# A change to a kernel

A Trainium2 kernel in Tile. Each change is traced through the code before it is run; then its result is given, and at the end why.

## The inputs

From the reference program:

~~~python
D_MODEL = 1024
BATCH = 1
SEQ = 512
DEPTH = 1
N_MEM = 256
A_HEADS = 4
A_HEAD_DIM = 64
A_V_DIM = 2 * A_HEAD_DIM
B_GROUPS = ((128, 1), (512, 4), (2048, 16))
B_HEADS_PER_GROUP = 4
B_HEAD_DIM = 128
C_HEADS = 4
C_HEAD_DIM = 128
N_BRANCHES = 3
BRANCH_WIDTH = 512
D_FF = -(-8 * D_MODEL // (3 * 256)) * 256
Q_BLOCK = 128
EPS = 1e-6
ALIBI_MAX_BIAS = 8.0
A_QK_COLS = A_HEADS * 2 * A_HEAD_DIM
A_V_COLS = A_HEADS * A_V_DIM
B_COLS = len(B_GROUPS) * B_HEADS_PER_GROUP * B_HEAD_DIM
C_Q_COLS = C_HEADS * C_HEAD_DIM
IN_SIZES = (A_QK_COLS, A_QK_COLS, A_V_COLS, B_COLS, B_COLS, B_COLS, C_Q_COLS)
D_IN = sum(IN_SIZES)
DEPTH_2 = 2
CHUNK = 64
D_MIX = D_MODEL
D_A = D_MIX // 2
D_B = D_MIX - D_A
HGRN_KDIM = 128
HGRN_HEADS = D_A // HGRN_KDIM
HGRN_VDIM = D_A // HGRN_HEADS
POOL_WINDOWS = (2, 4, 8, 16)
POOL_GROUPS = len(POOL_WINDOWS)
POOL_CH = D_B // POOL_GROUPS
D_IN_2 = 4 * D_A + D_B
D_FF_2 = ((8 * D_MODEL // 3) + 127) // 128 * 128
XA_HEADS = 4
def setup_inputs(seed=0):
    out = dict(first_inputs(seed))
    for name, value in second_inputs(seed + 1).items():
        if name != "x":
            out[name + "_2"] = value
    return out
def setup_inputs(seed=0):
    import zlib
    import numpy as np
    out = dict(_drawn_inputs(seed))
    spreads = {}
    factors = {'b_gate': 8.0,
     'a_q_norm': 4.396,
     'a_k_norm': 4.758,
     'a_lambda_k1': 8.0,
     'a_lambda_q2': 8.0,
     'a_subln': 4.902,
     'b_q_norm': 8.0,
     'b_k_norm': 8.0,
     'mem_norm': 8.0,
     'c_q_norm': 8.0,
     'c_k_norm': 8.0,
     'norm_ffn': 2.847,
     'xa_norm_2': 5.387,
     'mem_norm_2': 3.686,
     'ffn2_norm_2': 4.833}
    for name, (base, spread) in spreads.items():
        noise = np.random.default_rng([zlib.crc32(name.encode()), seed]).standard_normal(out[name].shape)
        drawn = base * np.exp(spread * noise) if base else spread * noise
        out[name] = __import__('jax').numpy.asarray(drawn.astype(out[name].dtype))
    for name, factor in factors.items():
        out[name] = (out[name] * factor).astype(out[name].dtype)
    return out
~~~

## The kernel

This version passes the check below. Parts that the changes do not touch are left out, as marked.

~~~python
from contextlib import ExitStack
import numpy as np
import concourse.bass as bass
import concourse.tile as tile
from concourse import mybir
F32 = mybir.dt.float32
F32R = mybir.dt.float32r
U32 = mybir.dt.uint32
I32 = mybir.dt.int32
U8 = mybir.dt.uint8
AF = mybir.ActivationFunctionType
ALU = mybir.AluOpType
AX = mybir.AxisListType
T, D, F, M = 512, 1024, 2816, 256
FT = F // 128
EPS = 1e-6
NEG = -1.0e30
FGROUPS = ((0, 8), (8, 8), (16, 6))
POOLW = (2, 4, 8, 16)
COLS = [
    ("norm_mix", 8), ("mem_norm", 8), ("norm_ffn", 8), ("b_gate", 24),
    ("a_q_norm", 1), ("a_k_norm", 1), ("a_subln", 1), ("b_q_norm", 1), ("b_k_norm", 1),
# ... lines 23 to 27 left out
COL = {}
NCOL = 0
# ... lines 30 to 32 left out
def wstat(w):
    k, m = w.shape
    return np.ascontiguousarray(
        w.reshape(k // 128, 128, m // 128, 128).transpose(2, 1, 0, 3)
    ).reshape(m // 128, 128, k)
def wmov(w):
    k, m = w.shape
    return np.ascontiguousarray(w.reshape(k // 128, 128, m).transpose(1, 0, 2)).reshape(128, -1)
def layout(i):
    a = {}
    perm = np.arange(T).reshape(128, 4).T.reshape(-1)
    x = i["x"][0]
    a["x"] = np.ascontiguousarray(x[perm].T).reshape(8, 128, T)
    a["mem"] = np.ascontiguousarray(i["mem"][0].T).reshape(8, 128, M)
    a["mem2"] = np.ascontiguousarray(i["mem_2"][0].T).reshape(8, 128, M)
    cols = np.zeros((128, NCOL), np.float32)
    for n, w in COLS:
        v = np.asarray(i[n], np.float32).reshape(-1)
        if v.size == 64:
            v = np.concatenate([v, v])
        cols[:, COL[n]:COL[n] + w] = v.reshape(w, 128).T
    a["cols"] = cols
    w = i["w_in"][0]
    aq, ak, av, bq, bk, bv, cq = np.split(w, np.cumsum([512, 512, 512, 1536, 1536, 1536]).tolist(), axis=1)
    units = []
    for h in range(4):
        s = slice(h * 128, h * 128 + 128)
        units.append(wmov(np.concatenate([aq[:, s], ak[:, s], av[:, s]], 1)))
    for j in range(4):
        for g in range(3):
            s = slice(g * 512 + j * 128, g * 512 + j * 128 + 128)
            units.append(wmov(np.concatenate([bq[:, s], bk[:, s], bv[:, s]], 1)))
    a["units"] = np.stack(units)
    a["wcq"] = wmov(cq)
    wm = i["w_mem_kv"][0]
    a["wck"], a["wcv"] = wmov(wm[:, :512]), wmov(wm[:, 512:])
    a["wgate"] = wstat(i["w_gate"][0])
    a["wbranch"] = np.stack([wstat(i["w_branch"][0, g]) for g in range(3)])
    a["wout"] = wstat(i["w_out"][0])
    a["w1"] = np.stack([wstat(i["w_ffn_gate"][0])] + [wstat(i[f"ffn{n}_w1_2"][l]) for l in range(2) for n in (1, 2)])
    a["w3"] = np.stack([wstat(i["w_ffn_up"][0])] + [wstat(i[f"ffn{n}_w3_2"][l]) for l in range(2) for n in (1, 2)])
    a["w2"] = np.stack([wstat(i["w_ffn_down"][0])] + [wstat(i[f"ffn{n}_w2_2"][l]) for l in range(2) for n in (1, 2)])
    wi = i["w_in_2"]
    a["wmix"] = np.stack([wstat(np.concatenate([wi[l][:, :1024], wi[l][:, 1536:]], 1)) for l in range(2)])
    a["wmixi"] = np.stack([wmov(wi[l][:, 1024:1536]) for l in range(2)])
    a["wpool"] = np.ascontiguousarray(i["pool_w_2"].transpose(0, 2, 1, 3)).reshape(2, 128, 512)
    a["wout2"] = np.stack([wstat(i["w_out_2"][l]) for l in range(2)])
    a["xwq"] = np.stack([wstat(i["xa_wq_2"][l]) for l in range(2)])
    a["xwk"] = np.stack([wstat(i["xa_wkv_2"][l][:, :1024]) for l in range(2)])
    a["xwv"] = np.stack([np.stack([wmov(i["xa_wkv_2"][l][:, 1024 + 512 * c:1536 + 512 * c]) for c in range(2)]) for l in range(2)])
    a["xwo"] = np.stack([wstat(i["xa_wo_2"][l]) for l in range(2)])
    a.update(constants())
    return a
def constants():
    s = np.arange(128)
    tok = lambda r, ss: 4 * ss + r
    delta = np.arange(-3, 4)
    dist = np.abs(4 * (s[None, None, :] - s[:, None, None]) + delta[None, :, None]).astype(np.float32)
    dist = dist.reshape(128, 896)
    ba = np.zeros((4, 128, 896), np.float32)
    for h in range(4):
        ba[h] = -(np.float32(2.0 ** (-8.0 * (h + 1) / 4)) * dist)
    bb = np.zeros((4, 128, 896 + 256), np.float32)
    ds = np.abs(s[None, :] - s[:, None])
    sl = np.exp2(-8.0 * np.arange(1, 13, dtype=np.float32) / 12).astype(np.float32)
    for j in range(4):
        bb[j][:, :896] = np.where(dist <= 64, -(sl[j] * dist), np.float32(NEG))
        d4 = (4 * ds).astype(np.float32)
        bb[j][:, 896:1024] = np.where(ds <= 64, -(sl[4 + j] * d4), np.float32(NEG))
        bb[j][:, 1024:] = np.where(ds % 4 == 0, -(sl[8 + j] * d4), np.float32(NEG))
    mk = np.zeros((128, 7, 64), np.float32)
    for n in range(7):
        h = 1 << n
        t = np.arange(128).reshape(-1, 2 * h)[:, h:].reshape(-1)
        m = (s[:, None] // (2 * h) == t[None, :] // (2 * h)) & (s[:, None] % (2 * h) < h)
        mk[:, n] = m
    ci = np.zeros((128, 64), np.float32)
    for j, w in enumerate(POOLW):
        ci[:, j * 16:(j + 1) * 16] = (np.float32(1.0) / np.minimum(np.arange(1, 17), w).astype(np.float32))[None]
    return {
        "bias_a": ba, "bias_b": bb, "masks": mk.reshape(128, 448), "cinv": ci,
        "ident": np.eye(128, dtype=np.float32),
    }
class Job:
    def __init__(self, gen):
        self.gen, self.done, self.res = gen, False, None
    def step(self):
        try:
            return next(self.gen)
        except StopIteration as e:
            self.done, self.res = True, e.value
            return 0.0
class Jobs:
    def __init__(self, tc):
        self.tc, self.queue, self.late, self.tails = tc, [], [], []
        self.due = self.since = 0.0
    def add(self, gen):
        j = Job(gen)
        self.queue.append(j)
        return j
    def defer(self, after, gen):
        j = Job(gen)
        self.late.append([after, j])
        return j
    def step(self):
        if self.late and (self.late[0][0] <= 0 or not self.queue):
            j = self.late.pop(0)[1]
            while not j.done:
                j.step()
            return 0.0
        if not self.queue:
            return None
        j = self.queue[0]
        t = j.step()
        if j.done:
            self.queue.pop(0)
        for l in self.late:
            l[0] -= t
        return t
    def pump(self, us):
        self.due += us
        while self.due > 0:
            t = self.step()
            if t is None:
                self.due = 0.0
                return
            self.due -= t
    def need(self, *jobs):
        for j in jobs:
            while not j.done:
                self.step()
    def tail(self, gen):
        j = Job(gen)
        self.tails.append(j)
        return j
    def step_tails(self):
        if self.tails:
            with self.tc.high_priority(offset=TP):
                self.tails[0].step()
            if self.tails[0].done:
                self.tails.pop(0)
    def finish(self, scale=1.0):
        while self.tails:
            self.step_tails()
            self.pump(scale)
    def weave(self, gen, scale=1.0):
        while True:
            try:
                with self.tc.high_priority(offset=HP):
                    gap = next(gen)
            except StopIteration as e:
                return e.value
            self.since += gap
            if self.since >= 1.0:
                self.since = 0.0
                self.step_tails()
            self.pump(gap * scale)
class Builder:
    def __init__(self, ctx, tc, t, out, dbg=None, plan=None):
        self.tc, self.nc, self.t, self.out, self.dbg = tc, tc.nc, t, out, dbg or {}
        p = lambda name, bufs, **k: ctx.enter_context(tc.tile_pool(name=name, bufs=bufs, **k))
        PS = bass.MemoryType.PSUM
        self.const = p("const", 1)
        self.wpool = p("wpool", 3)
        self.s4 = p("s4", S4)
        self.wk = p("wk", 2)
        self.st = p("st", 4)
        self.jobs = Jobs(tc)
        self.plan, self.used, self.fetched = plan, [], []
        self.keep = p("dram", 1, space=bass.MemoryType.DRAM).tile([2, 8, 128, 512], F32, name="keep")
        self.pmm = p("pmm", NMM, space=PS)
        self.po = p("po", NPO, space=PS)
        self.ps = p("ps", NPS, space=PS)
    def pair(self, name):
        return self.s4.tile([128, 2, 512], F32R, tag="s4", name=name)
    def f4(self, name, shape=(128, 1024)):
        return self.s4.tile(list(shape), F32, tag="s4", name=name)
    def r4(self, name, shape=(128, 1024)):
        return self.s4.tile(list(shape), F32R, tag="s4", name=name)
    def zt(self, name):
        return self.wk.tile([128, 1024], F32, tag="z", name=name, bufs=NZ)
    def ptile(self, name, shape):
        return self.wk.tile(list(shape), F32R, tag="pt", name=name, bufs=NPT)
    def f2(self, name, n=512):
        return self.wk.tile([128, 528], F32, tag="f2", name=name, bufs=NF2)[:, :n]
    def stat(self, name, n=16):
        return self.st.tile([128, n], F32, tag="stat", name=name, bufs=16)
    def astat(self, name):
        return self.st.tile([128, 16], F32, tag="astat", name=name, bufs=8)
    def bank(self, name, n=512):
        return self.pmm.tile([128, n], F32, tag="mm", name=name)
    def sbank(self, name, n=512):
        return self.ps.tile([128, n], F32, tag="ps", name=name)
    def col(self, name, i=0):
        c = COL[name] + i
        return self.cols[:, c:c + 1]
    def split(self, hi, lo, src, scale=None):
        nc = self.nc
        if scale is None:
            nc.scalar.copy(hi, src)
            nc.vector.tensor_tensor(lo, src, hi.bitcast(F32), op=ALU.subtract)
        else:
            nc.scalar.activation(hi, src, AF.Copy, scale=scale)
            nc.vector.scalar_tensor_tensor(lo, src, scale, hi.bitcast(F32), op0=ALU.mult, op1=ALU.subtract)
    def mm3(self, out, ah, al, bh, bl, start, stop):
        mm = self.nc.tensor.matmul
        mm(out, ah, bh, start=start, stop=False)
        mm(out, ah, bl, start=False, stop=False)
        mm(out, al, bh, start=False, stop=stop)
    def wload(self, name, *idx, cols=None):
        key = (name, idx, cols)
        self.used.append(key)
        if self.plan is None:
            return self.wfetch(key)
        n = len(self.used)
        assert self.plan[n - 1] == key
        while len(self.fetched) < min(n + AHEAD, len(self.plan)):
            self.fetched.append(self.wfetch(self.plan[len(self.fetched)]))
        return self.fetched[n - 1]
    def wfetch(self, key):
        name, idx, cols = key
        src = self.t[name]
        for i in idx:
            src = src[i]
        if cols:
            src = src[:, cols[0]:cols[1]]
        n = src.shape[-1]
        raw = self.wpool.tile([128, 1024], F32, tag="wraw", name="wraw", bufs=WRAW)
        hi = self.wpool.tile([128, 1024], F32R, tag="whi", name="whi", bufs=WHL)
        lo = self.wpool.tile([128, 1024], F32R, tag="wlo", name="wlo", bufs=WHL)
        self.nc.sync.dma_start(out=raw[:, :n], in_=src)
        self.split(hi[:, :n], lo[:, :n], raw[:, :n])
        return hi, lo
    def rsqrt(self, y, v, n):
        nc = self.nc
        h = self.stat("rs_h")[:, :n]
        t = self.stat("rs_t")[:, :n]
        nc.vector.tensor_scalar(h, v, -0.5, None, op0=ALU.mult)
        nc.vector.tensor_scalar(y.bitcast(U32), v.bitcast(U32), 1, None, op0=ALU.logical_shift_right)
        nc.vector.tensor_scalar(y.bitcast(I32), y.bitcast(I32), -1, 0x5F3759DF, op0=ALU.mult, op1=ALU.add)
        for _ in range(3):
            nc.vector.tensor_tensor(t, y, y, op=ALU.mult)
            nc.vector.tensor_tensor(t, t, h, op=ALU.mult)
            nc.vector.scalar_tensor_tensor(y, t, 1.5, y, op0=ALU.add, op1=ALU.mult)
    def colsum_rsqrt(self, sq, nt, ones):
        ps = self.sbank("ms")
        self.colsum(ps, 0, sq, nt, ones)
        return self.mean_rsqrt(ps, nt)[:, :nt]
    def colsum(self, ps, c, sq, nt, ones):
        for b in range(nt):
            self.nc.tensor.matmul(ps[:, c + b:c + b + 1], sq[:, b * 128:(b + 1) * 128], ones, start=True, stop=True)
    def mean_rsqrt(self, ps, n):
        v = self.stat("ms_v")[:, :n]
        self.nc.vector.tensor_scalar(v, ps[:, :n], EPS, None, op0=ALU.add)
        r = self.st.tile([128, 8], F32, tag="rt", name="rt", bufs=6)
        self.rsqrt(r[:, :n], v, n)
        return r
    def bcast(self, r, nt):
        nc = self.nc
        ps = self.sbank("bc")
        for b in range(nt):
            nc.tensor.matmul(ps[:, b * 128:(b + 1) * 128], r[:, b:b + 1].to_broadcast([128, 128]), self.ident,
                             start=True, stop=True)
        o = self.wk.tile([128, 512], F32, tag="rb", name="rb", bufs=2)
        nc.scalar.copy(o[:, :nt * 128], ps[:, :nt * 128])
        return o
    def sumsq(self, xs, n, add=None):
        nc = self.nc
        add = add or nc.gpsimd
        acc = self.f2("acc", n)
        for k in range(8):
            if k == 0:
                nc.scalar.activation(acc, xs[k], AF.Square)
            else:
                s = self.f2("sq")[:, :n]
                nc.scalar.activation(s, xs[k], AF.Square)
                add.tensor_tensor(acc, acc, s, op=ALU.add)
        return acc
    def gained(self, xs, norm, off, n=512):
        hs = []
        if n == 512:
            for k in range(8):
                h = self.pair(f"h{k}")
                self.split(h[:, 0], h[:, 1], xs[k], self.col(norm, off + k))
                hs.append((h[:, 0], h[:, 1]))
        else:
            for k in range(0, 8, 2):
                h = self.s4.tile([128, 2, 2, n], F32R, tag="s4", name=f"m{k}")
                for e in range(2):
                    self.split(h[:, e, 0], h[:, e, 1], xs[k + e], self.col(norm, off + k + e))
                    hs.append((h[:, e, 0], h[:, e, 1]))
        return hs
    def prep(self, xs, norm, off=0):
        h = self.gained(xs, norm, off)
        r = self.colsum_rsqrt(self.sumsq(xs, 512), 4, self.onesD)
        return h, r, self.bcast(r, 4)
    def gemm_fm(self, out, w, hs, order=None, base=0, start=True, stop=True):
        order = order or range(len(hs))
        wh, wl = w
        for n, k in enumerate(order):
            s = slice((base + k) * 128, (base + k + 1) * 128)
            self.mm3(out, wh[:, s], wl[:, s], hs[k][0], hs[k][1],
                     start=start and n == 0, stop=stop and n == len(order) - 1)
    def gemm_steps(self, out, w, hs, order=None, **kw):
        order = list(order or range(len(hs)))
        for n, k in enumerate(order):
            if n:
                yield out.shape[-1] * 3 / 2400
            self.gemm_fm(out, w, hs, order=[k], start=n == 0, stop=n == len(order) - 1, **kw)
    def gemm_tm(self, outs, wsrc, n, hs):
        mm = self.nc.tensor.matmul
        step = 2
        for k0 in range(0, 8, step):
            wh, wl = self.wload(*wsrc, cols=(k0 * n, (k0 + step) * n))
            for tt, o in enumerate(outs):
                for k in range(k0, k0 + step):
                    c = slice((k - k0) * n, (k - k0 + 1) * n)
                    ts = slice(tt * 128, tt * 128 + 128)
                    mm(o, hs[k][0][:, ts], wh[:, c], start=k == 0, stop=False)
                    mm(o, hs[k][0][:, ts], wl[:, c], start=False, stop=False)
                    mm(o, hs[k][1][:, ts], wh[:, c], start=False, stop=k == 7)
                yield n * step * 3 / 2400
    def load_x(self):
        xs = self.xtiles("x")
        for k in range(8):
            self.nc.sync.dma_start(out=xs[k], in_=self.t["x"][k])
        return xs
    def xtiles(self, name):
        ts = [self.f4(name, (128, 2, 512)) for _ in range(4)]
        return [ts[k // 2][:, k % 2] for k in range(8)]
    def dump(self, name, aps):
        if name in self.dbg:
            for n, ap in enumerate(aps):
                self.nc.sync.dma_start(out=self.dbg[name][n], in_=ap)
    def setup(self):
        nc, t = self.nc, self.t
        c = self.const
        self.ident = c.tile([128, 128], F32, name="ident")
        self.cols = c.tile([128, NCOL], F32, name="cols")
        nc.scalar.dma_start(out=self.cols, in_=t["cols"])
        nc.scalar.dma_start(out=self.ident, in_=t["ident"])
        self.cinv = c.tile([128, 64], F32, name="cinv")
        self.masks = c.tile([128, 576], U8, name="masks")
        self.ones = c.tile([128, 128], F32, name="ones")
        nc.vector.memset(self.ones, 1.0)
        self.onesD = c.tile([128, 1], F32, name="onesD")
        nc.vector.memset(self.onesD, 1.0 / D)
        self.ones128 = c.tile([128, 1], F32, name="ones128")
        nc.vector.memset(self.ones128, 1.0 / 128)
        self.one = self.ones[:, 0:1]
        d = c.tile([128, 48], F32, name="derived")
        self.gqa, self.gsub, self.gqb, self.gqc, self.nlam = (d[:, n:n + 1] for n in range(5))
        nc.vector.tensor_scalar(self.gqa, self.col("a_q_norm"), 64 ** -0.5, None, op0=ALU.mult)
        nc.vector.tensor_scalar(self.gsub, self.col("a_subln"), 0.8, None, op0=ALU.mult)
        nc.vector.tensor_scalar(self.gqb, self.col("b_q_norm"), 128 ** -0.5, None, op0=ALU.mult)
        nc.vector.tensor_scalar(self.gqc, self.col("c_q_norm"), 128 ** -0.5, None, op0=ALU.mult)
        self.bgh = c.tile([128, 24], F32, name="bgh")
        b = COL["b_gate"]
        nc.vector.tensor_scalar(self.bgh, self.cols[:, b:b + 24], 0.5, None, op0=ALU.mult)
        self.hnh = c.tile([128, 8], F32, name="hnh")
        b = COL["hgrn_norm_2"]
        nc.vector.tensor_scalar(self.hnh, self.cols[:, b:b + 8], 0.5, None, op0=ALU.mult)
        self.d = d
    def setup_lam(self):
        nc, d = self.nc, self.d
        l = COL["a_lambda_q1"]
        pr = d[:64, 8:10]
        nc.vector.tensor_tensor(pr[:, 0:1], self.cols[:64, l:l + 1], self.cols[:64, l + 1:l + 2], op=ALU.mult)
        nc.vector.tensor_tensor(pr[:, 1:2], self.cols[:64, l + 2:l + 3], self.cols[:64, l + 3:l + 4], op=ALU.mult)
        ps = self.sbank("lam")
        nc.tensor.matmul(ps[:, :2], self.ones[:64], pr, start=True, stop=True)
        nc.scalar.activation(d[:, 10:12], ps[:, :2], AF.Exp)
        nc.vector.tensor_scalar(self.nlam, d[:, 10:11], d[:, 11:12], 0.2, op0=ALU.subtract, op1=ALU.add)
        nc.vector.tensor_scalar(self.nlam, self.nlam, -1.0, None, op0=ALU.mult)
    def setup_lb(self):
        nc = self.nc
        nc.scalar.dma_start(out=self.cinv, in_=self.t["cinv"])
        mk = self.f2("mk", 448)
        nc.scalar.dma_start(out=mk, in_=self.t["masks"])
        nc.vector.tensor_copy(self.masks[:, :448], mk)
        nc.vector.tensor_copy(self.masks[:, 448:], self.ident)
        c = self.const.tile([128, 12, 4], F32, name="lbt")
        l = COL["lb_logits_2"]
        a0, a1 = self.cols[:, l:l + 4], self.cols[:, l + 4:l + 8]
        mx, e0, e1, s, r, lb, om, ln1, ln2, g, df, w = (c[:, n] for n in range(12))
        tt, ts, act = nc.vector.tensor_tensor, nc.vector.tensor_scalar, nc.scalar.activation
        tt(mx, a0, a1, op=ALU.max)
        tt(e0, a0, mx, op=ALU.subtract)
        tt(e1, a1, mx, op=ALU.subtract)
        act(e0, e0, AF.Exp)
        act(e1, e1, AF.Exp)
        tt(s, e0, e1, op=ALU.add)
        nc.vector.reciprocal(r, s)
        tt(e0, e0, r, op=ALU.mult)
        tt(e1, e1, r, op=ALU.mult)
        tt(lb, e0, e1, op=ALU.add)
        tt(lb, lb, e0, op=ALU.subtract)
        ts(om, lb, -1.0, 1.0, op0=ALU.mult, op1=ALU.add)
        for src, dst in ((lb, ln1), (om, ln2)):
            ts(g, src, 0.0, NEG, op0=ALU.is_le, op1=ALU.mult)
            ts(w, src, 2.0 ** -60, None, op0=ALU.max)
            act(dst, w, AF.Ln)
            tt(dst, dst, g, op=ALU.add)
        tt(df, ln2, ln1, op=ALU.subtract)
        self.om, self.lnlb, self.lnom, self.lndf = om, ln1, ln2, df
    def ffn(self, xs, idx, norm, off, rscale):
        nc = self.nc
        h, _, rb = self.prep(xs, norm, off)
        for f0, nf in FGROUPS:
            g = []
            for f in range(f0, f0 + nf):
                pg, pu = self.bank("pg"), self.bank("pu")
                self.gemm_fm(pg, self.wload("w1", idx, f), h)
                self.gemm_fm(pu, self.wload("w3", idx, f), h)
                tg, s, tu, pr = self.f2("tg"), self.f2("sg"), self.f2("tu"), self.f2("pr")
                nc.vector.tensor_tensor(tg, pg, rb, op=ALU.mult)
                nc.scalar.activation(s, tg, AF.Silu)
                nc.vector.tensor_tensor(tu, pu, rb, op=ALU.mult)
                nc.gpsimd.tensor_tensor(pr, s, tu, op=ALU.mult)
                gp = self.pair("g")
                self.split(gp[:, 0], gp[:, 1], pr)
                g.append((gp[:, 0], gp[:, 1]))
            for d in range(8):
                p = self.bank("pd")
                self.gemm_fm(p, self.wload("w2", idx, d, cols=(f0 * 128, (f0 + nf) * 128)), g)
                nc.vector.scalar_tensor_tensor(xs[d], p, rscale, xs[d], op0=ALU.mult, op1=ALU.add)
    def headnorm(self, R, nseg, w):
        nc = self.nc
        sq = self.f4("sqr")
        n = nseg * w
        nc.gpsimd.tensor_tensor(sq[:, :n], R, R, op=ALU.mult)
        v = self.stat("hn_v")[:, :nseg]
        nc.vector.tensor_reduce(v, sq[:, :n].rearrange("p (a b) -> p a b", a=nseg), axis=AX.X, op=ALU.add)
        nc.vector.tensor_scalar(v, v, 1.0 / w, EPS, op0=ALU.mult, op1=ALU.add)
        f = self.stat("hn_f")[:, :nseg]
        self.rsqrt(f, v, nseg)
        r3 = R.rearrange("p (a b) -> p a b", a=nseg)
        nc.vector.tensor_tensor(r3, r3, f[:, :, None].to_broadcast([128, nseg, w]), op=ALU.mult)
    def unit(self, u, h, r, gq, gk, seg, whole=False):
        nc = self.nc
        b = [self.bank("pu", 384) for _ in range(4)]
        yield from self.gemm_tm(b, ("units", u), 384, h)
        R = self.f4("R", (128, 4, 256))
        v = self.wk.tile([128, 512], F32, tag="vf", name="vf", bufs=NVF) if whole else self.pair("v")
# ... lines 477 to 503 left out
    def unit_res(self, job):
        self.jobs.need(job)
        late, v = job.res
        self.jobs.need(late)
        return late.res[0], late.res[1], v
# ... lines 509 to 529 left out
    def staged(self, n, *stages):
        for t in range(n + len(stages) - 1):
            for i in range(len(stages) - 1, -1, -1):
                if 0 <= t - i < n:
                    yield stages[i](t - i)
    def attn_a(self, hd, u):
# ... lines 536 to 539 left out
        po = self.po.tile([128, 512], F32, tag="po", name="po")
# ... lines 541 to 561 left out
        def turn(r):
            z = zs.pop(r)
            if r % 2 == 0:
                pts[r // 2] = self.ptile("pt", (128, 2, 4, 256))
            pt, c = pts[r // 2], slice(r % 2 * 128, r % 2 * 128 + 128)
            tr = self.sbank("tr")
            for kt in range(4):
                ks = slice(kt * 128, kt * 128 + 128)
                nc.tensor.transpose(tr[:, ks], z[:, ks], self.ident)
            self.split(pt[:, 0, :, c], pt[:, 1, :, c], tr.rearrange("p (a b) -> p a b", a=4))
            return 1.0
        def pv(r):
            if r % 2 == 0:
                return 0.0
            qs = slice((r - 1) * 128, (r + 1) * 128)
            pt = pts.pop(r // 2)
            for kt in range(4):
                ks = slice(kt * 128, kt * 128 + 128)
                self.mm3(po[:, qs], v[:, 0, ks], v[:, 1, ks], pt[:, 0, kt], pt[:, 1, kt], kt == 0, kt == 3)
            return 1.0
        yield from self.staged(4, scores, turn, pv)
        return self.jobs.tail(self.unit_rms_fm([po], "oa", [self.gsub]))
    def attn_b(self, j, us):
        nc = self.nc
# ... lines 586 to 589 left out
        po = self.po.tile([128, 512], F32, tag="po", name="po")
# ... lines 591 to 611 left out
        def turn(r):
# ... lines 613 to 616 left out
            p2 = p2s[r] = self.wk.tile([128, 256], F32, tag="pt2", name="pt2", bufs=3)
# ... lines 618 to 640 left out
        yield from self.staged(4, scores, turn, pv)
        o = self.pair("ob")
        self.split(o[:, 0], o[:, 1], po)
        return o[:, 0], o[:, 1]
    def attn_mem(self, score, pvs, sc=None):
# ... lines 646 to 669 left out
        def tail():
# ... lines 671 to 678 left out
            for vt in pvs:
                po = self.po.tile([128, 512], F32, tag="po", name="po")
                for mt in range(2):
                    self.mm3(po, vt[mt][0], vt[mt][1], pt[:, 0, mt], pt[:, 1, mt], mt == 0, mt == 1)
                o = self.pair("om")
                self.split(o[:, 0], o[:, 1], po)
                outs.append((o[:, 0], o[:, 1]))
            return outs
        return self.jobs.tail(tail())
    def load_mem(self, src):
        ms = []
        for k in range(0, 8, 4):
            m = self.f4("mem", (128, 4, 256))
            for e in range(4):
                self.nc.sync.dma_start(out=m[:, e], in_=src[k + e])
                ms.append(m[:, e])
        return ms
    def gate_pre(self, g, d, h, rb, th):
        pg = self.bank("pg")
        wg = self.wload("wgate", g * 8 + d)
        yield from self.gemm_steps(pg, wg, h)
        tg = self.f2("tg")
        self.nc.vector.tensor_tensor(tg, pg, rb, op=ALU.mult)
        self.nc.scalar.activation(th, tg, AF.Tanh, bias=self.bgh[:, g * 8 + d:g * 8 + d + 1], scale=0.5)
        yield 0.64
# ... lines 704 to 718 left out
    def block1(self):
# ... lines 720 to 727 left out
        K = self.f4("K", (128, 2, 512))
# ... lines 729 to 756 left out
        for e in range(2):
            R = self.f4("Rq", (128, 2, 512))
# ... lines 759 to 767 left out
        def attn_c(i):
# ... lines 769 to 775 left out
            def score(out, qt):
                qs = slice(qt * 128, qt * 128 + 128)
                self.mm3(out, cq[:, 0, qs], cq[:, 1, qs], kp[:, 0, ko:ko + 256], kp[:, 1, ko:ko + 256], True, True)
            vs = slice(i * 128, i * 128 + 128)
            return (yield from self.attn_mem(score, [[(v[:, 0, vs], v[:, 1, vs]) for v in cv]]))
        oc, oa, ob = [], [], []
        jc = [J.weave(attn_c(i), GC) for i in range(4)]
        acc = [self.f4("acc", (128, 2, 512)) for _ in range(4)]
# ... lines 784 to 786 left out
        for n in range(4):
# ... lines 788 to 796 left out
            gates(2, 2 * n + 1, oc, True)
            oa.append(J.weave(self.attn_a(n, u), GA))
        ubs[2] = unit_b(2)
        ths, ga, pre = [], iter(range(8)), iter(range(8))
        def th_next():
            d = next(pre)
            if d % 2 == 0:
                self.tp = self.f4("th", (128, 2, 512))
            ths.append(self.tp[:, d % 2])
            J.add(self.gate_pre(1, d, h, rb, ths[d]))
        for j in range(4):
            if j == 0:
                J.finish(GA)
                oa = [a.res[0] for a in oa]
            for _ in range((3, 2, 3, 0)[j]):
                gates(0, next(ga), oa, False)
            if j == 3:
                th_next()
# ... lines 815 to 819 left out
            else:
                for _ in range(4):
                    th_next()
            ob.append(J.weave(self.attn_b(j, us), GB))
        self.dump("oa", [a[0].bitcast(F32) for a in oa])
        self.dump("ob", [a[0].bitcast(F32) for a in ob])
        self.dump("oc", [a[0].bitcast(F32) for a in oc])
        ah = []
        for d in range(8):
            J.need(gates(1, d, ob, False, ths[d] if d < len(ths) else None))
            p = self.pair("ah")
            self.split(p[:, 0], p[:, 1], acc[d // 2][:, d % 2])
            ah.append((p[:, 0], p[:, 1]))
        xn = self.xtiles("xn")
        for d in range(8):
            xo = self.f2("xo")
            nc.sync.dma_start(out=xo, in_=t["x"][d])
            p = self.bank("po")
            self.gemm_fm(p, self.wload("wout", d), ah)
            v = lambda a: a.rearrange("p (r s) -> p r s", r=4)
            nc.vector.scalar_tensor_tensor(xn[d].rearrange("p (s r) -> p r s", r=4), v(p), 0.5, v(xo),
                                           op0=ALU.mult, op1=ALU.add)
        return xn
    def mix(self, xs, l):
# ... lines 844 to 848 left out
        Q = [self.f4("Q") for _ in range(2)]
        Z = [self.f4("Z") for _ in range(2)]
        P = [None, None]
# ... lines 852 to 856 left out
        L = [self.f4("L") for _ in range(2)]
        K = [self.f4("K") for _ in range(2)]
# ... lines 859 to 866 left out
        P = Z
        for e in range(2):
            act(K[e], K[e], AF.Exp, scale=-1.0)
        if l == 1:
# ... lines 871 to 876 left out
            for e, c, s, n in hs:
                nc.vector.tensor_scalar(P[e][:, s], P[e][:, s], self.lnom[:, n:n + 1], self.lnlb[:, n:n + 1],
                                        op0=ALU.add, op1=ALU.max)
                nc.vector.tensor_scalar(K[e][:, s], K[e][:, s], self.om[:, n:n + 1], None, op0=ALU.mult)
            for e in range(2):
                tt(P[e], P[e], L[e], op=ALU.add)
        J = self.jobs
        V, G, ob = [None] * 2, [None] * 2, [None] * 4
        def values():
            b = [self.bank("pi") for _ in range(4)]
            yield from self.gemm_tm(b, ("wmixi", l), 512, h)
            for n in range(4):
                if n % 2 == 0:
                    V[n // 2] = self.f4("V", (128, 2, 512))
                nc.scalar.mul(V[n // 2][:, n % 2], b[n], r[:, n:n + 1])
        def gate(m):
            if m % 2 == 0:
                G[m // 2] = self.f4("G")
            p = self.bank("pg")
            wg = self.wload("wmix", l, 8 + m)
            yield from self.gemm_steps(p, wg, h)
            tg, th = self.f2("tg"), self.f2("th")
            tt(tg, p, rb, op=ALU.mult)
            act(th, tg, AF.Tanh, scale=0.5)
            stt(G[m // 2][:, (m % 2) * 512:(m % 2 + 1) * 512], th, 1.0, tg, op0=ALU.add, op1=ALU.mult)
            yield 0.64
# ... lines 903 to 906 left out
        def pool(j):
# ... lines 908 to 928 left out
            def late():
                p = self.bank("pp")
                ws = slice(j * 128, j * 128 + 128)
                self.mm3(p, wp[:, 0, ws], wp[:, 1, ws], yp[:, 0], yp[:, 1], True, True)
                o = self.pair("ob")
                self.split(o[:, 0], o[:, 1], p, self.col("pool_scale_2", l * 4 + j))
                ob[j] = (o[:, 0], o[:, 1])
                yield 0.7
            return J.defer(8.0, late())
# ... lines 938 to 946 left out
        jkv = J.add(self.mem_kv(l, jm))
        oa = []
        for e in range(2):
            oa.append(J.weave(self.hgrn(e, Q[e], K[e], P[e], V, G, l, jv, jg), GH))
        return oa, ob, jkv
    def mix_out(self, oa, ob, l):
        nc, J = self.nc, self.jobs
        pre = []
        def begin():
            for d in range(NPRE):
                p, w = self.bank("pd"), self.wload("wout2", l, d)
                pre.append((p, w))
                for c in range(0, 4, 2):
                    self.gemm_fm(p, w, [None] * 4 + ob, order=(4 + c, 5 + c), start=c == 0, stop=False)
                    yield 1.3
        J.add(begin())
        J.finish(GF)
        J.need(*J.queue)
        o = [a for j in oa for a in j.res] + ob
        xs = self.xtiles("x")
        for d in range(8):
# ... lines 968 to 979 left out
    def hgrn(self, e, q, k, P, V, Gs, l, jv, jg):
        nc = self.nc
        act, tt = nc.scalar.activation, nc.vector.tensor_tensor
        S = self.f4("S")
        nc.gpsimd.memset(S, 0.0)
        AT = self.zt("AT").rearrange("p (a b) -> p a b", a=8)
# ... lines 986 to 989 left out
        mm = lambda o, a, b: nc.tensor.matmul(o, a, b, start=True, stop=True)
# ... lines 991 to 998 left out
        def halves(a, hs):
            v = a.rearrange("p (g c) -> p g c", c=2 * hs)
            return v[:, :, :hs], v[:, :, hs:]
        X = self.f4("X1", (128, 1, 512)), self.f4("X2", (128, 2, 512))
        for n in range(9):
# ... lines 1004 to 1017 left out
            if n < 8:
                G_ = 1024 // (2 * hs)
                nc.gpsimd.tensor_tensor(Sl, Sl, Pr[:, :, hs - 1:hs].to_broadcast([128, G_, hs]), op=ALU.add)
                tt(Pr, Pr, Pl[:, :, hs - 1:hs].to_broadcast([128, G_, hs]), op=ALU.add)
            ps = self.sbank("lv")
            if n < 7:
                for b in range(8):
                    c = slice(b * 64, b * 64 + 64)
                    mm(ps[:, c], ks[:, b * 128:b * 128 + 128], eq[:, c])
                    yield 1 / 8
                at = AT.rearrange("p a (g c) -> p a g c", c=2 * hs)[:, :, :, hs:]
                mk = self.masks[:, None, n * 64:(n + 1) * 64].to_broadcast([128, 8, 64])
                nc.vector.copy_predicated(at, mk.rearrange("p a (g c) -> p a g c", c=hs),
                                          ps.rearrange("p (a g c) -> p a g c", a=8, c=hs))
            elif n == 7:
                for b in range(4):
                    s = slice(b * 128, b * 128 + 128)
                    mm(ps[:, s], ek[:, s], eq[:, s])
                    yield 1 / 4
                nc.scalar.copy(X[0][:, 0], ps)
            else:
                for c in range(2):
                    if c:
                        ps = self.sbank("lv")
                    for b in range(2):
                        s, ts = slice(c * 256 + b * 128, c * 256 + b * 128 + 128), slice(c * 256, c * 256 + 256)
                        mm(ps[:, b * 256:(b + 1) * 256], ek[:, s], eq[:, ts])
                        yield 1 / 4
                    nc.scalar.copy(X[1][:, c], ps)
        def tail():
            self.jobs.need(jv)
            pos = [self.po.tile([128, 512], F32, tag="po", name="po"), self.sbank("po1")]
            for c, po in enumerate(pos):
                vs = slice((2 * e + c) * 128, (2 * e + c + 1) * 128)
                for b in range(4):
                    bs = slice(b * 128, b * 128 + 128)
                    x1 = slice((2 * c + b // 2) * 128, (2 * c + b // 2 + 1) * 128)
                    src = [(b, AT[:, 4 * c + b])]
                    if b % 2:
                        src.append((b - 1, X[0][:, 0, x1]))
                    if b >= 2:
                        for n in range(2):
                            src.append((n, X[1][:, c, n * 256 + (b - 2) * 128:n * 256 + (b - 1) * 128]))
                    for n, (sb, a) in enumerate(src):
                        nc.tensor.matmul(po[:, bs], V[sb // 2][:, sb % 2, vs], a, start=n == 0, stop=n == len(src) - 1)
            n = l * 4 + 2 * e
            self.jobs.need(*jg[2 * e:2 * e + 2])
            return (yield from self.unit_rms_fm(pos, "oh", [self.hnh[:, n + c:n + c + 1] for c in range(2)],
                                                [Gs[e][:, c * 512:(c + 1) * 512] for c in range(2)]))
        return self.jobs.tail(tail())
    def mem_stats(self):
        nc = self.nc
        mem = self.load_mem(self.t["mem2"])
        r = self.colsum_rsqrt(self.sumsq(mem, M), 2, self.onesD)
        self.rm2 = self.const.tile([128, 2], F32, name="rm2")
        nc.vector.tensor_copy(self.rm2, r[:, :2])
        self.rmb2 = self.const.tile([128, 256], F32, name="rmb2")
        nc.vector.tensor_copy(self.rmb2, self.bcast(r, 2)[:, :256])
    def mem_prep(self, l):
        mem = self.load_mem(self.t["mem2"])
        yield 0.0
        return self.gained(mem, "mem_norm_2", l * 8, M)
    def mem_kv(self, l, jm):
        nc, t = self.nc, self.t
        mg = jm.res
        ks = []
        for m in range(8):
            if m % 2 == 0:
                kp = self.pair("xk")
            p = self.bank("pk", 256)
            wk = self.wload("xwk", l, m)
            yield from self.gemm_steps(p, wk, mg)
            tk = self.f2("tk", 256)
            nc.vector.tensor_tensor(tk, p, self.rmb2, op=ALU.mult)
            c = slice((m % 2) * 256, (m % 2) * 256 + 256)
            self.split(kp[:, 0, c], kp[:, 1, c], tk)
            ks.append((kp[:, 0, c], kp[:, 1, c]))
            yield 0.32
        vs = [[None, None], [None, None]]
        for c in range(2):
            b = [self.bank("pv") for _ in range(2)]
            yield from self.gemm_tm(b, ("xwv", l, c), 512, mg)
            for mt in range(2):
                v = self.pair("xv")
                self.split(v[:, 0], v[:, 1], b[mt], self.rm2[:, mt:mt + 1])
                vs[mt][c] = v
        return ks, vs
    def xattn(self, xs, kv, l):
        nc, t = self.nc, self.t
        ks, vs = kv
        h = self.gained(xs, "xa_norm_2", l * 8)
        r = self.colsum_rsqrt(self.sumsq(xs, 512), 4, self.onesD)
        sc = self.st.tile([128, 4], F32, tag="sc", name="sc", bufs=2)
        nc.vector.tensor_scalar(sc, r, 1.0 / 16, None, op0=ALU.mult)
        J = self.jobs
        def query(m):
            p = self.bank("pq")
            wq = self.wload("xwq", l, m)
            yield from self.gemm_steps(p, wq, h)
            q = self.pair("xq")
            self.split(q[:, 0], q[:, 1], p)
            yield 0.64
            return q
        jq = [J.add(query(m)) for m in range(8)]
        J.pump(15.0)
        os = []
        for i in range(4):
            J.need(*jq[2 * i:2 * i + 2])
            qs = [j.res for j in jq[2 * i:2 * i + 2]]
            def score(out, qt, qs=qs, i=i):
                s = slice(qt * 128, qt * 128 + 128)
                for c in range(2):
                    self.mm3(out, qs[c][:, 0, s], qs[c][:, 1, s], ks[2 * i + c][0], ks[2 * i + c][1], c == 0, c == 1)
            pvs = []
            for c in range(2):
                o = slice((i % 2) * 256 + c * 128, (i % 2) * 256 + c * 128 + 128)
                pvs.append([(vs[mt][i // 2][:, 0, o], vs[mt][i // 2][:, 1, o]) for mt in range(2)])
            os.append(J.weave(self.attn_mem(score, pvs, sc), GX))
        J.finish()
        os = [o for j in os for o in j.res]
        for d in range(8):
            p = self.bank("pd")
            self.gemm_fm(p, self.wload("xwo", l, d), os)
            nc.vector.tensor_tensor(xs[d], p, xs[d], op=ALU.add)
    def final(self, xs):
        nc = self.nc
        r = self.colsum_rsqrt(self.sumsq(xs, 512), 4, self.onesD)
        rb = self.bcast(r, 4)
        for k in range(8):
            y = self.f2("y")
            nc.vector.scalar_tensor_tensor(y, xs[k], self.col("final_norm_2", k), rb, op0=ALU.mult, op1=ALU.mult)
            nc.sync.dma_start(out=self.out[k], in_=y)
    def run(self, phases="all"):
        self.setup()
        if phases in ("all", "b1"):
            xs = self.block1()
        else:
            xs = self.load_x()
        self.setup_lb()
        self.mem_stats()
        self.dump("x1", xs)
        if phases == "b1":
            return self.final(xs)
        self.ffn(xs, 0, "norm_ffn", 0, 1.0)
        self.dump("x2", xs)
        if phases == "ffn":
            return self.final(xs)
        for l in range(2):
            self.ffn(xs, 1 + 2 * l, "ffn1_norm_2", l * 8, 0.5)
            self.dump(f"f1_{l}", xs)
            oa, ob, jkv = self.mix(xs, l)
            xs = self.mix_out(oa, ob, l)
            self.dump(f"mix_{l}", xs)
            self.xattn(xs, jkv.res, l)
            self.dump(f"xa_{l}", xs)
            self.ffn(xs, 2 + 2 * l, "ffn2_norm_2", l * 8, 0.5)
            self.dump(f"f2_{l}", xs)
        self.final(xs)
S4 = 27
NVF = 4
NZ = 3
NPT = 2
NF2 = 7
WRAW = 3
WHL = 3
AHEAD = 3
NMM, NPS, NPO = 4, 3, 1
TL = True
JM = 7
HP, TP = 0, 0
NPRE, GF = 3, 2.0
H0, H1 = 1.0, 1.0
GA, GB, GC, GH, GX = 3, 3.5, 1.5, 5, 2.5
class Planned(Exception):
    pass
def build(nc, arrays, phases="all", dbg=()):
    import concourse.bacc as bacc
    def trace(nc, plan):
        t = {}
        for n, a in arrays.items():
            t[n] = nc.dram_tensor(f"in_{n}_dram", a.shape, mybir.dt.from_np(a.dtype), kind="ExternalInput").ap()
        out = nc.dram_tensor("out_0_dram", (8, 128, T), F32, kind="ExternalOutput").ap()
        dt = {n: nc.dram_tensor(f"dbg_{n}", (k, 128, T), F32, kind="ExternalOutput").ap() for n, k in dbg}
        with tile.TileContext(nc, schedule_with_timeline_sim=TL) as tc, ExitStack() as ctx:
            b = Builder(ctx, tc, t, out, dt, plan)
            b.run(phases)
            if plan is None:
                raise Planned(b.used)
    try:
        trace(bacc.Bacc("TRN2", target_bir_lowering=False, num_devices=1), None)
    except Planned as e:
        plan = e.args[0]
    trace(nc, plan)
def kernel(**inputs):
    import concourse.bacc as bacc
    from concourse.bass_utils import run_bass_kernel_spmd
    arrays = layout({k: np.asarray(v) for k, v in inputs.items()})
    nc = bacc.Bacc("TRN2", target_bir_lowering=False, num_devices=1)
    build(nc, arrays)
    res = run_bass_kernel_spmd(nc, [{f"in_{n}_dram": a for n, a in arrays.items()}], core_ids=[0])
    o = res.results[0]["out_0_dram"]
    return np.ascontiguousarray(o.reshape(D, T).T).reshape(1, T, D)
~~~

## The check

Each version is built for the chip and then run in the instruction-level simulator with its race detector on. The run must end, and the outputs must be finite and agree with the reference within bounds. A version can fail by a data race, a semaphore race, a deadlock, NaN or inf, wrong values, a read of memory that it has not written, or a refusal by the build. The simulator fills memory that was never written with NaN and refuses most reads of bytes that still belong to an earlier tile. Tile gives a tile its slot at its first write; tiles of one tag take their slots in the order in which the code first writes them, while other ready work may be reordered; a deadlock over slots is found when the kernel is built.

## Change 1, to the kernel above

~~~diff
--- before.py
+++ after.py
@@ -194,7 +194,7 @@
         PS = bass.MemoryType.PSUM
         self.const = p("const", 1)
         self.wpool = p("wpool", 3)
-        self.s4 = p("s4", S4)
+        self.s4 = p("s4", 1)
         self.wk = p("wk", 2)
         self.st = p("st", 4)
         self.jobs = Jobs(tc)
@@ -204,11 +204,12 @@
         self.po = p("po", NPO, space=PS)
         self.ps = p("ps", NPS, space=PS)
     def pair(self, name):
-        return self.s4.tile([128, 2, 512], F32R, tag="s4", name=name)
+        return self.slot(name, (128, 2, 512), F32R)
+    def slot(self, name, shape, dtype):
+        tag = TAGS.get(name, "s4")
+        return self.s4.tile(list(shape), dtype, tag=tag, name=name, bufs=SLOTS[tag])
     def f4(self, name, shape=(128, 1024)):
-        return self.s4.tile(list(shape), F32, tag="s4", name=name)
-    def r4(self, name, shape=(128, 1024)):
-        return self.s4.tile(list(shape), F32R, tag="s4", name=name)
+        return self.slot(name, shape, F32)
     def zt(self, name):
         return self.wk.tile([128, 1024], F32, tag="z", name=name, bufs=NZ)
     def ptile(self, name, shape):
@@ -317,7 +318,7 @@
                 hs.append((h[:, 0], h[:, 1]))
         else:
             for k in range(0, 8, 2):
-                h = self.s4.tile([128, 2, 2, n], F32R, tag="s4", name=f"m{k}")
+                h = self.slot(f"m{k}", (128, 2, 2, n), F32R)
                 for e in range(2):
                     self.split(h[:, e, 0], h[:, e, 1], xs[k + e], self.col(norm, off + k + e))
                     hs.append((h[:, e, 0], h[:, e, 1]))
@@ -1173,10 +1174,12 @@
             self.ffn(xs, 2 + 2 * l, "ffn2_norm_2", l * 8, 0.5)
             self.dump(f"f2_{l}", xs)
         self.final(xs)
-S4 = 27
-NVF = 4
+S4, SO, SR = 21, 8, 0
+SLOTS = {"s4": S4, "o": SO, "r": SR}
+TAGS = dict.fromkeys(("oa", "ob", "om", "oh", "g", "ah"), "o") | dict.fromkeys((), "r")
+NVF = 3
 NZ = 3
-NPT = 2
+NPT = 1
 NF2 = 7
 WRAW = 3
 WHL = 3
~~~

### Trace

1. The diff, hunk by hunk.
   - Pool `s4` gets default `bufs` 1. `S4` no longer sizes the pool directly.
   - `pair` and `f4` go through a new `slot`, which picks a tag by tile name from `TAGS` (default `"s4"`) and `bufs=SLOTS[tag]`. `r4` is removed.
   - The narrow branch of `gained` allocates its `m{k}` tiles through `slot`.
   - Constants: tag `s4` has 21 slots, tag `o` has 8 and tag `r` has 0. Names `oa`, `ob`, `om`, `oh`, `g`, `ah` go to `o`. `NVF` goes 4 to 3 and `NPT` goes 2 to 1. No index, semaphore or PSUM pool changes.

2. Space. Each `s4` or `o` slot is 1024 fp32, 4096 bytes per partition. Before: 27 × 4 KiB + 4 × 2 KiB (`vf`) + 2 × 8 KiB (`pt` at (128, 2, 4, 256)) = 132 KiB. After: 29 × 4 + 3 × 2 + 8 = 130 KiB. The sum shrinks, so SBUF space does not refuse the build.

3. Names. `slot` takes `name, shape, dtype`. `pair` passes `(128, 2, 512), F32R`, `f4` passes `shape, F32`, and `gained` passes `(128, 2, 2, n), F32R` with n = 256, again 4 KiB. `SLOTS` and `TAGS` are module globals read at call time. Tag `r` has zero slots, but `dict.fromkeys((), "r")` is empty, so no tile asks for it. No printed line calls `r4`; calls in left-out parts cannot be seen. Dtypes and shapes are those used before.

4. Tag `o` in `ffn`. Does the second group lock? Group (0, 8) writes 8 `g` tiles and fills all 8 slots. Its `pd` loop, d = 0..7, reads them and comes before the first `g` of group (8, 8). That ninth `g` waits only for the earlier `pd` matmuls, and these need `mm` banks that `scalar_tensor_tensor` frees into `xs`. The last group has 6. Nothing circular here.

5. Tag `o` in `block1`. Four `om` and four `oa` make 8. `ob` 0 is the ninth and needs the release of an `oc` tile, whose readers are the `gates(2, ...)` jobs queued earlier. Later `ah` 4 is the ninth against four `ob` and `ah` 0..3, while `gates(1, 5..7, ob)` come after it in the code. Does this close a cycle? Those gates write into `acc`, and no printed line makes them write an `o` tile or read `ah`. They are other ready work that may be scheduled past the waiting split. The body of `gates` is left out, so this stays a squeeze, with no cycle shown on the printed lines.

6. `NPT` = 1 and `NVF` = 3. In `attn_a`, `pts[1]` is first written at r = 2, in `turn(2)`. `staged` runs later stages first: at t = 3, `pv(1)` runs before `turn(2)`. So the readers of the first `pt` are in the code before the second, and it waits only for them. `vf` has three slots; prefetch of a fourth has to wait. The deciding part of `unit` is left out.

7. Tag `s4` with 21 slots in `xattn`. What is live at entry? `xs` comes from `mix_out`, `xs = self.xtiles("x")`: 4 tiles, read again at `nc.vector.tensor_tensor(xs[d], p, xs[d], op=ALU.add)` at the end. `mem_kv` returns `ks` from `kp = self.pair("xk")` at m = 0, 2, 4, 6: 4 tiles. It returns `vs` from `self.pair("xv")` for c, mt in 2 × 2: 4 tiles. Names `x`, `xk`, `xv` are not in `TAGS`, so 12 slots of `s4` are held.

8. `h = self.gained(xs, "xa_norm_2", l * 8)` takes the n == 512 branch and writes 8 pairs `h0`..`h7`, also tag `s4`. The total is 20. `sumsq` uses `f2`, so it adds none. One slot is left.

9. Now the queries. `jq = [J.add(query(m)) for m in range(8)]`. Each runs `p = self.bank("pq")`, a gemm over all eight `h`, then `q = self.pair("xq")` and `self.split(q[:, 0], q[:, 1], p)`. `xq` is not in `TAGS` either.
   - m = 0: `xq` 0 takes slot 21 and its bank is freed.
   - m = 1: its gemm fills a bank. `xq` 1 has no slot, so the split cannot run and the bank stays held.
   - m = 2, 3, 4: the gemms can run, but their `xq` tiles stand behind `xq` 1 in the tag's order. Queries 1..4 now hold four banks, and `NMM` is 4.
   - m = 5: `self.bank("pq")` has no slot, so no matmul can start.

10. Can some `s4` slot be released? The test goes by holder.
   - `h0`..`h7`: each is read by every query, 5, 6 and 7 included, so none is released before m = 7.
   - `xq` 0: read by the `score` of i = 0, whose loop over c uses both `qs[0]` and `qs[1]`. It needs `xq` 1 for the c = 1 matmuls; the accumulation over c covers every qt, so `xq` 0's tile has later readers behind that head's second half. Only the first score outputs could run early.
   - Even if score banks allow all four qt to finish the c = 0 matmuls, `NPS` is 3, and a score bank is evacuated only after its c = 1 matmuls. Score's bank is allocated in `attn_mem`'s left-out lines.
   - `ks`, `vs`: read by later heads; `vs[mt][0]` waits for the probabilities of i = 0 and 1, and `ks[0]` and `ks[1]` for the scores of i = 0.
   - `xs`: the last adds wait for all `os`.

11. Correction to step 10 on `xq` 0: in-order accumulation with c = 0 then c = 1 in each `score` call puts the qt = 1, c = 0 read of `xq` 0 behind the qt = 0, c = 1 matmul, which needs `xq` 1, if matmuls keep code order. The Trainium skill's TensorE page says matmuls start and complete in program order, but that order is fixed by the scheduler. Where it reorders, whether the three-bank bound of `NPS` applies rests on left-out `attn_mem` lines. Releasing `xq` 0 early would at first give up just one slot, which `xq` 1 would take.

12. Is it resolved in the passing code? There 27 slots leave 7 after the same 20, with the earlier `oh`/`ob` tiles released by `mix_out`'s projections. The first four `xq` fit, so the first two heads can score and release theirs, query 7 gets a bank, its gemm is the last reader of `h`, and 8 slots come back. So 27 suffices exactly where 21 does not: moving `om` and the others out gives `xq` nothing.

13. Weighing. The cycle is: `xq` 1 waits for an `s4` slot, held by `h` until query 5 to 7 matmuls; query 5 waits for an `mm` bank, held by queries 1 to 4 until their `xq` splits. It arises in layer 0 on any schedule that keeps the tag order, and it is a slot deadlock that the build should report. The squeezes in `block1` and `mix` might lock earlier, with the same class. No race, stale read or space refusal is found. The forecast is a deadlock at build.

Verdict before the run: it deadlocks (chance of passing: 4 in 100).

### Result

The version deadlocked.

~~~text
DeadlockException: Deadlock detected!
Tile xq_13712 (needed by I-13713, InstTensorCopy from kernel.py::233) is waiting for a slot of tag 's4' of pool 's4' (bufs=21); all of that tag's slots are held by h0_13576, h1_13579, h2_13582, h3_13585, h4_13588, h5_13591, h6_13594, h7_13597, x_13357, x_13358, x_13359, x_13360, xk_12593, xk_12710, xk_12832, xk_12921, xq_13678, xv_13119, xv_13122, xv_13247, xv_13250.
Tile pq_13936 (needed by I-13943, InstMatmult from kernel.py::240) is waiting for a slot of tag 'mm' of pool 'pmm' (bufs=4); all of that tag's slots are held by pq_13681, pq_13715, pq_13771, pq_13862.
Tile whi_13938 (needed by I-13941, InstTensorCopy from kernel.py::233) is waiting for a slot of tag 'whi' (without tag= or offset=, a tile's tag is its name) of pool 'wpool' (bufs=3); all of that tag's slots are held by whi_13717, whi_13773, whi_13864.
Tile wraw_14228 (needed by I-14231, InstDMACopy from kernel.py::264) is waiting for a slot of tag 'wraw' (without tag= or offset=, a tile's tag is its name) of pool 'wpool' (bufs=3); all of that tag's slots are held by wraw_13937, wraw_14008, wraw_14082.
If the tiles on a line above must be live at the same time, raise bufs= for their tag or give some of them another tag.
  line 1219, in kernel: build(nc, arrays)
  line 1213, in build: trace(nc, plan)
  line 1204, in trace: with tile.TileContext(nc, schedule_with_timeline_sim=TL) as tc, ExitStack() as ctx:
~~~

## Trying a fix

Step 9 found it: `xq_13712` is `xq` 1, `pq_13681` to `pq_13862` are queries 1 to 4, and `pq_13936` is query 5. The `s4` line holds 8 `h`, 4 `x`, 4 `xk`, 4 `xv` and 1 `xq`. `TAGS` must give `xq` the idle `o` slots.

~~~diff
--- before.py
+++ after.py
@@ -1177,5 +1177,5 @@
 S4, SO, SR = 21, 8, 0
 SLOTS = {"s4": S4, "o": SO, "r": SR}
-TAGS = dict.fromkeys(("oa", "ob", "om", "oh", "g", "ah"), "o") | dict.fromkeys((), "r")
+TAGS = dict.fromkeys(("oa", "ob", "om", "oh", "g", "ah", "xq"), "o") | dict.fromkeys((), "r")
 NVF = 3
 NZ = 3
~~~

In `xattn`, `s4` then holds 20 of 21 slots. `mix_out` frees tag `o`, so eight `xq` fit. The `om` pair of head i comes after its scores have freed two `xq`, so at most 2(i+1) + 8 - 2(i+1) = 8 are live in code order. Space stays the same. The main risk is layer 1's `mix`, whose left-out `if l == 1` lines may need more of `s4`; layer 0 got past its own `mix`, so a pass is likely. Chance of passing: 86 in 100.

The patched version passed the check.

The run confirms that the slot cycle is gone and that layer 1's `mix` fits; the patched version was not run on a chip. The patch cures the fault. It gives up separate slots: `xq` and `om` now share the eight `o` slots. That the scores of head i precede its `om` pair rests partly on left-out `attn_mem` lines. It is not the only possible repair: the message also names a higher `bufs` for the tag, which was not tried.

## Why change 1 failed

The rule is the message's own: a tile waits until a slot of its tag is free. All eight `query` jobs read every `h`, so their results need room before `h` can go. Before the change, 27 slots left seven for `xq` and `om`, so the first heads could score and release their `xq`, and a PSUM bank could take the eighth result. With four banks, 24 slots would let all eight gemms finish even before any head's scores release an `xq`; with such releases fewer might do.

On a chip. The build stops while the instructions are being ordered, so no program exists and nothing reaches a chip.

The trace in hindsight. The forecast was right, by the real cause. Steps 7 to 9 decided it, with step 10's reading of `h`. Step 12's count for 27 slots holds and the version with 27 slots passes the check. Step 10's three-bank bound, and step 11's use of it, rested on left-out `attn_mem` lines. Step 2 recounts to 132 and 130 KiB. The `block1` squeeze of step 5 was not what stopped the build: every tile that waits in the message belongs to the `xattn` queries or the weight prefetch. The patched version keeps `ob` and `ah` in tag `o` with 8 slots and passes, so that squeeze closes no cycle.

To carry over. When a shared tag's slots are cut or split by name, count at each phase the tiles that stay live while its outputs are written, and check that the outputs which must be written before those inputs can be released still have slots, counting also the PSUM banks that can hold unsplit results and the slots that the outputs' own readers can free in the meantime.
